# Two-stream transformer backbone with gated delta mixer, attention and feed-forward layers

A Trainium2 kernel in Tile, and a series of changes to it. Each change is traced through the code, then its result is given.

The kernel keeps the residual in `r` and its normalised transpose in `hi` and `lo`, and `mm3` forms a weight product from three F32R matmuls on high and low parts. `load_w` brings raw weights into two `wr` slots, and `split_w` turns them into `wh` and `wl` tiles. `ab_proj` walks a list of weight chunks with `need` and `chunk`, sends each projection through a PSUM bank, convolves the query, key and value ones, and builds the decay matrices in `ab_gram`. `ab_solve` inverts small triangular blocks on the vector engine while `ab_attn_proj` prepares queries, keys and values for the attention. Slots are granted per tag in code order, and semaphores made at build time order conflicting accesses to a tile, except between two TensorE instructions, which get queue order only.

## The inputs

The reference program's inputs, by name, type and shape:

~~~text
x: float32 [1, 256, 1024]
c: float32 [1, 1024]
ctx: float32 [1, 256, 1024]
c_ctx: float32 [1024]
ada_w: float32 [2, 1024, 9216]
ada_b: float32 [2, 9216]
ln_g: float32 [2, 3, 1024]
ln_b: float32 [2, 3, 1024]
ffn_w_gu: float32 [2, 2, 1024, 5632]
ffn_w_down: float32 [2, 2, 2816, 1024]
ab_w_in: float32 [1, 1024, 2832]
ab_conv_w: float32 [1, 5, 1536]
ab_a_log: float32 [1, 2, 4]
ab_dt_bias: float32 [1, 2, 4]
ab_gnorm: float32 [1, 128]
ab_sink: float32 [1, 8]
ab_w_out: float32 [1, 1024, 1024]
c_w_in: float32 [1, 1024, 1536]
c_q_norm: float32 [1, 128]
c_k_norm: float32 [1, 128]
c_w_out: float32 [1, 1024, 1024]
~~~

## The kernel

This version passes the check below. Parts that the changes do not touch are left out, as marked.

~~~python
from contextlib import ExitStack, contextmanager
import numpy as np
import concourse.bass as bass
import concourse.tile as tile
from concourse import mybir
from concourse._compat import with_exitstack
from concourse.masks import make_identity
F32 = mybir.dt.float32
F32R = mybir.dt.float32r
AF = mybir.ActivationFunctionType
ALU = mybir.AluOpType
AX = mybir.AxisListType
PSUM = bass.MemoryType.PSUM
DRAM = bass.MemoryType.DRAM
D = 1024
KD = 8
TOK = 512
LAT = 256
DFF = 2816
NFF = 22
HFF = 11
EPS = 1e-6
ALPHA = 4.0 ** 0.25
WR_BUFS = 2
CORE, EXT = 2, 4
LAT_TAGS = ("gu", "gu", "gu", "x")
class Backbone:
    def __init__(self, ctx, tc, io):
        self.ctx, self.tc, self.nc, self.io = ctx, tc, tc.nc, io
        pool = lambda name, bufs=1, **kw: ctx.enter_context(tc.tile_pool(name=name, bufs=bufs, **kw))
        self.pool = pool
        self.const = pool("const")
        self.res = pool("res")
        self.wts = pool("wts", reuse_waits="tile")
        self.dram = pool("dram", space=DRAM)
        self.chain, self.pending, self.ctx_tag, self.lnpool = None, None, "dn", None
        self.lat_tags = LAT_TAGS
    def new_ht(self):
        self.hi = self.res.tile([128, KD, TOK], F32R, tag="hthi", name="ht_hi")
        self.lo = self.res.tile([128, KD, TOK], F32R, tag="htlo", name="ht_lo")
    def phase_pool(self, name):
        return self.tc.tile_pool(name=name, bufs=1, reuse_waits="tile")
    @contextmanager
    def psum(self, **bufs):
        with self.tc.tile_pool(name="ps", bufs=1, space=PSUM, reuse_waits="tile") as self.ps:
            self.ps_bufs = bufs
            yield
    def bank(self, tag, name=None):
        return self.ps.tile([128, 512], F32, tag=tag, name=name or tag, bufs=self.ps_bufs[tag])
    def setup(self):
        nc, c, io = self.nc, self.const, self.io
        self.ident = c.tile([128, 128], F32, name="ident")
        make_identity(nc, self.ident)
        self.mhalf = c.tile([128, 16], F32, name="mhalf")
        nc.gpsimd.memset(self.mhalf, -0.5)
        self.phalf = c.tile([128, 16], F32, name="phalf")
        nc.gpsimd.memset(self.phalf, 0.5)
        self.st = c.tile([128, KD, 32], F32, name="st")
        nc.gpsimd.memset(self.st, 0.0)
        self.cols = c.tile([128, 18, KD, 2], F32, name="cols")
        self.lncol = c.tile([128, 2, 6, KD], F32, name="lncol")
        self.r = self.res.tile([128, 4, D], F32, tag="r", name="r")
        self.new_ht()
        self.gsc = self.dram.tile([6, 2, D], F32, name="gsc")
        cc = c.tile([16, 128], F32, name="cc")
# ... lines 66 to 73 left out
        lg = c.tile([96, 128], F32, name="lg")
# ... lines 75 to 79 left out
    def ada_steps(self, u, startup=False):
# ... lines 81 to 84 left out
        def begin():
            br = self.adp.tile([128, 512], F32, tag="br", name="br", bufs=1)
# ... lines 87 to 95 left out
        def step(k):
            if k == 0:
                begin()
            if startup and k >= 2 and k < 6:
                wa = self.wts.tile([128, 2048], F32, tag="wr", name="wa", bufs=WR_BUFS)
            else:
                wa = self.adp.tile([128, 2048], F32, tag="wa", name="wa", bufs=2)
# ... lines 103 to 120 left out
        def end():
            rows = self.adp.tile([128, 512], F32, tag="rows", name="rows", bufs=1)
# ... lines 123 to 143 left out
    def load_gate(self, sub, lat_only=False):
        nc = self.nc
        self.gate = self.row.tile([128, 2, D], F32, tag="gate", name="gate", bufs=1)
        for j in range(1 if lat_only else 2):
            nc.gpsimd.dma_start(
                out=self.gate[:, j, :], in_=self.gsc[sub, j, :].partition_broadcast(128)
            )
    def load_ln(self, sub):
        nc, io = self.nc, self.io
        l, s = divmod(sub, 3)
        self.lnr = (self.lnpool or self.row).tile([128, 2, D], F32, tag="gate", name="lnr", bufs=1)
# ... lines 155 to 157 left out
    def mod_cols(self, sub):
# ... lines 159 to 161 left out
        A = self.const.tile([128, KD, 2], F32, tag="mA", name="mA", bufs=2)
        B = self.const.tile([128, KD, 2], F32, tag="mB", name="mB", bufs=2)
# ... lines 164 to 203 left out
    def h32(self):
        if self.lnpool:
            return self.sp.tile([128, 1024], F32, tag="ws", name="h32", bufs=2)[:, 0:LAT]
        return self.row.tile([128, LAT], F32, tag="h32", name="h32", bufs=3)
    def norm_tb(self, tb):
        nc = self.nc
        x = self.r[:, tb, :]
        st = self.const.tile([128, 2, 6], F32, tag="bns", name="bns", bufs=4)
        for h in range(2):
            nc.vector.bn_stats(out=st[:, h, :], in_=x[:, h * 512:(h + 1) * 512])
        mv = self.const.tile([128, 4], F32, tag="mv", name="mv", bufs=4)
# ... lines 215 to 219 left out
        )
    def affine_tb(self, tb, after):
        nc = self.nc
        x = self.r[:, tb, :]
        i = nc.gpsimd.tensor_tensor(out=x, in0=x, in1=self.lnr[:, 0, :], op=ALU.mult)
        self.after(i, [after])
        nc.gpsimd.tensor_tensor(out=x, in0=x, in1=self.lnr[:, 1, :], op=ALU.add)
    def load_w(self, src, eng=None):
        a, b = src.shape[1], src.shape[2]
        t = self.wts.tile([128, 2048], F32, tag="wr", name="wr", bufs=WR_BUFS)
        v = t[:, 0:a * b].rearrange("p (a b) -> p a b", a=a)
        (eng or self.nc.sync).dma_start(out=v, in_=src)
        return v
    def split_w(self, raw, ext=False, eng=None):
        a, b = raw.shape[1], raw.shape[2]
        nc = self.nc
        x, bufs = ("e", EXT) if ext else ("c", CORE)
        pool = self.wts
        if ext not in (True, False):
            pool, x, bufs = ext, "", 2
        hi = pool.tile([128, 1024], F32R, tag="wh" + x, name="wh", bufs=bufs)
        lo = pool.tile([128, 1024], F32R, tag="wl" + x, name="wl", bufs=bufs)
        hv = hi[:, 0:a * b].rearrange("p (a b) -> p a b", a=a)
        lv = lo[:, 0:a * b].rearrange("p (a b) -> p a b", a=a)
        nc.scalar.activation(out=hv, in_=raw, func=AF.Copy)
        (eng or nc.vector).tensor_tensor(out=lv, in0=raw, in1=hv.bitcast(F32), op=ALU.subtract)
        return hv, lv
    def link(self, inst):
        if self.chain is not None:
            if self.chain:
                self.after(inst, self.chain[-1:])
            self.chain.append(inst)
    def mm3(self, out, lhs, rhs, start, stop):
        nc = self.nc
        self.link(nc.tensor.matmul(out=out, lhsT=lhs[0], rhs=rhs[0], start=start, stop=False))
        self.link(nc.tensor.matmul(out=out, lhsT=lhs[0], rhs=rhs[1], start=False, stop=False))
        self.link(nc.tensor.matmul(out=out, lhsT=lhs[1], rhs=rhs[0], start=False, stop=stop))
    def proj(self, pt, hv, lv, rg, m=128):
        t0, t1 = rg
        for k in range(KD):
            self.mm3(
                pt[0:m, t0:t1], (hv[:, k, 0:m], lv[:, k, 0:m]),
                (self.hi[:, k, t0:t1], self.lo[:, k, t0:t1]), k == 0, k == KD - 1,
            )
    def ffn(self, sub, tail, lat_only=False, fill=()):
# ... lines 265 to 268 left out
        NT = LAT if lat_only else TOK
        fill = list(fill)
        fp = self.fp
        raws = {}
        def weights(ch):
            p = ch // 2
            if p not in raws:
                raws.clear()
                raws[p] = [self.load_w(wgu[:, :, o + 256 * p:o + 256 * p + 256]) for o in (0, DFF)]
            cc = (ch % 2) * 128
            return [self.split_w(raws[p][q][:, :, cc:cc + 128], ch % 3 > 0) for q in range(2)]
        def evac(c, pts):
            sg = fp.tile([128, NT], F32, tag="sg", name="sg", bufs=2)
# ... lines 282 to 289 left out
        for n, (c0, c1) in enumerate(parts):
            h_hi = fp.tile([128, 8, NT], F32R, tag="hhi", name="hhi")
            h_lo = fp.tile([128, 8, NT], F32R, tag="hlo", name="hlo")
# ... lines 293 to 313 left out
    def down_weights(self, w, k0, k1, dh, plan):
# ... lines 315 to 320 left out
        return ws
    def down_begin(self, w, h_hi, h_lo, order):
        ws = self.down_weights(w, 0, 4, 0, "cc")
        pts = [self.bank("dn", f"pdn{t}") for t in range(4)]
        for t in order:
            for kc in range(4):
                sl = slice(t * 128, (t + 1) * 128)
                self.mm3(pts[t], (h_hi[:, kc, sl], h_lo[:, kc, sl]), ws[kc], kc == 0, False)
        return pts, order
# ... lines 330 to 361 left out
    def add_y(self, pt, t, dh, mul, first):
# ... lines 363 to 365 left out
        tm = self.row.tile([128, 512], F32, tag="tm", name="tm", bufs=2)
# ... lines 367 to 375 left out
    def load_x(self):
        nc, io = self.nc, self.io
        nc.scalar.dma_start(out=self.r[:, 0:2, :], in_=io["x"][0].rearrange("(t p) d -> p t d", p=128))
        nc.scalar.dma_start(out=self.r[:, 2:4, :], in_=io["ctx"][0].rearrange("(t p) d -> p t d", p=128))
    def boundary(self, sub, streams=(0, 1), affine=(0, 1)):
        def norm(half):
            for tb in (2 * half, 2 * half + 1):
                self.norm_tb(tb)
        def rows(last):
            self.load_ln(sub)
            for j in affine:
                for tb in (2 * j, 2 * j + 1):
                    self.affine_tb(tb, last)
        def context():
            norm(1)
            rows(self.transpose_tb(1))
# ... lines 392 to 407 left out
    def start_context(self):
        f, self.pending = self.pending, None
        if f:
            f()
    def finish(self, sub, out):
        nc = self.nc
        V = nc.vector
        def tail(tb, operands):
            if operands:
                return
            if tb == 0:
                self.load_ln(sub)
            x = self.r[:, tb, :]
            st = self.const.tile([128, 2, 6], F32, tag="bns", name="bns", bufs=4)
            for h in range(2):
                V.bn_stats(out=st[:, h, :], in_=x[:, h * 512:(h + 1) * 512])
            mv = self.const.tile([128, 4], F32, tag="mv", name="mv", bufs=4)
            V.bn_aggr(out=mv[:, 0:2], in_=st)
            V.tensor_scalar(out=mv[:, 2:3], in0=mv[:, 1:2], scalar1=EPS, scalar2=None, op0=ALU.add)
            nc.gpsimd.tensor_tensor(out=mv[:, 3:4], in0=mv[:, 2:3], in1=self.mhalf[:, 0:1], op=ALU.pow)
            V.scalar_tensor_tensor(
                out=x, in0=x, scalar=mv[:, 0:1], in1=self.lnr[:, 0, :], op0=ALU.subtract, op1=ALU.mult
            )
            for h in range(2):
                xh = x[:, h * 512:(h + 1) * 512]
                V.scalar_tensor_tensor(
                    out=xh, in0=xh, scalar=mv[:, 3:4], in1=self.lnr[:, 1, h * 512:(h + 1) * 512],
                    op0=ALU.mult, op1=ALU.add,
                )
                nc.sync.dma_start(out=out[0, tb * 128:(tb + 1) * 128, h * 512:(h + 1) * 512], in_=xh)
        return tail
    def ffn_phase(self, sub, fill=(), lat_only=False, pre=None, tail=None):
        with self.phase_pool("ada") as self.adp, self.phase_pool("ffn") as self.fp, self.phase_pool("row") as self.row, \
                self.psum(gu=3, x=1, dn=4):
            if pre:
                pre()
            self.ffn(sub, tail, lat_only, fill)
    def ab_setup(self):
        nc, io, c, P = self.nc, self.io, self.const, 128
        self.identR = c.tile([P, P], F32R, name="identR")
        nc.vector.tensor_copy(out=self.identR, in_=self.ident)
        self.maskR = c.tile([P, 2, P], F32R, name="maskR")
        self.tri = c.tile([P, 2, P], F32, name="tri")
        tmp = self.row.tile([P, 512], F32, tag="tm", name="tm", bufs=2)[:, 0:P]
# ... lines 452 to 463 left out
        self.ones = c.tile([P, P], F32, name="ones")
        nc.gpsimd.memset(self.ones, 1.0)
        self.sel = c.tile([64, 8], F32R, name="sel")
        V = nc.vector
# ... lines 468 to 470 left out
        cw = self.row.tile([P, 512], F32, tag="tm", name="tm", bufs=2)[0:60, 0:P]
# ... lines 472 to 474 left out
        self.cw = c.tile([P, 5, 12], F32, name="cwc")
        nc.vector.tensor_copy(out=self.cw.rearrange("p j k -> p (j k)"), in_=pt[:, 0:60])
        self.hd = c.tile([P, 2, 8], F32, name="hd")
        nc.gpsimd.dma_start(out=self.hd[:, 0], in_=io["ab_a_log"][0].rearrange("d h -> (d h)").partition_broadcast(P))
        nc.gpsimd.dma_start(out=self.hd[:, 1], in_=io["ab_dt_bias"][0].rearrange("d h -> (d h)").partition_broadcast(P))
        self.gn = c.tile([P, 1], F32, name="gn")
        nc.gpsimd.dma_start(out=self.gn, in_=io["ab_gnorm"][0].rearrange("(p o) -> p o", o=1))
        self.sink = c.tile([P, 8], F32, name="sink")
        nc.gpsimd.dma_start(out=self.sink, in_=io["ab_sink"][0].partition_broadcast(P))
    @contextmanager
    def temps(self, **bufs):
        with self.phase_pool("tmp") as self.tp:
            self.tp_bufs = bufs
            yield
    def tmp(self, tag):
        return self.tp.tile([128, 512], F32, tag=tag, name=tag, bufs=self.tp_bufs[tag])
    def sm(self, shape, name):
        return self.abc.tile(shape, F32, name=name)
    def ab_gates(self, w):
        nc, P = self.nc, 128
        sm = self.sm
        V = nc.vector
        sh = [P, 4, 8]
        bc = lambda v: v.unsqueeze(1).to_broadcast(sh)
        state = {}
        def project(hv, lv):
            pt = self.bank("g", "pg")
            self.proj(pt, hv, lv, (0, TOK), m=16)
            state["gf"] = self.tmp("m")[0:16, :]
            V.tensor_copy(out=state["gf"], in_=pt[0:16, :])
        def scalars():
            pt = self.bank("r", "pgt")
            for tb in range(4):
                nc.tensor.transpose(
                    out=pt[:, tb * 16:(tb + 1) * 16], in_=state["gf"][:, tb * P:(tb + 1) * P],
                    identity=self.ident[:16, :16],
                )
            gt = sm([P, 4, 16], "gt")
            V.tensor_copy(out=gt.rearrange("p a b -> p (a b)"), in_=pt[:, 0:64])
            y, u, s, q, beta, g = (sm(sh, n) for n in ("gy", "gu", "gs", "gq", "beta", "gg"))
            nc.scalar.activation(out=beta, in_=gt[:, :, 0:8], func=AF.Exp, scale=-1.0)
            V.tensor_tensor(out=y, in0=gt[:, :, 8:16], in1=bc(self.hd[:, 1]), op=ALU.add)
            V.scalar_tensor_tensor(out=u, in0=y, scalar=-1.0, in1=y, op0=ALU.mult, op1=ALU.min)
            nc.scalar.activation(out=u, in_=u, func=AF.Exp)
            ea = sm([P, 8], "ea")
            nc.scalar.activation(out=ea, in_=self.hd[:, 0], func=AF.Exp)
            V.tensor_scalar(out=beta, in0=beta, scalar1=1.0, scalar2=None, op0=ALU.add)
            V.reciprocal(out=beta, in_=beta)
            V.tensor_scalar(out=s, in0=u, scalar1=2.0, scalar2=None, op0=ALU.add)
            V.reciprocal(out=s, in_=s)
            V.tensor_tensor(out=s, in0=s, in1=u, op=ALU.mult)
            V.tensor_tensor(out=u, in0=s, in1=s, op=ALU.mult)
            V.tensor_scalar(out=q, in0=u, scalar1=1.0 / 19, scalar2=None, op0=ALU.mult)
            for n in (17, 15, 13, 11, 9, 7, 5, 3):
                V.scalar_tensor_tensor(out=q, in0=q, scalar=1.0 / n, in1=u, op0=ALU.add, op1=ALU.mult)
            V.scalar_tensor_tensor(out=q, in0=q, scalar=1.0, in1=s, op0=ALU.add, op1=ALU.mult)
            V.tensor_scalar(out=y, in0=y, scalar1=0.0, scalar2=None, op0=ALU.max)
            V.scalar_tensor_tensor(out=y, in0=q, scalar=2.0, in1=y, op0=ALU.mult, op1=ALU.add)
            V.scalar_tensor_tensor(out=g, in0=y, scalar=-1.0, in1=bc(ea), op0=ALU.mult, op1=ALU.mult)
            self.beta, state["g"] = beta, g
        def sums():
            g = state["g"]
            pt = self.bank("r", "pgc")
            for d in range(2):
                nc.tensor.matmul(
                    out=pt[:, d * 16:(d + 1) * 16], lhsT=self.tri[:, d], rhs=g[:, :, 4 * d:4 * d + 4],
                    start=True, stop=True,
                )
            nc.tensor.matmul(out=pt[:, 32:64], lhsT=self.ones, rhs=g, start=True, stop=True)
            self.gc, self.neggc = sm(sh, "gc"), sm(sh, "neggc")
            V.tensor_copy(
                out=self.gc.rearrange("p t (d h) -> p d t h", d=2),
                in_=pt[:, 0:32].rearrange("p (d t h) -> p d t h", d=2, t=4),
            )
            V.tensor_scalar(out=self.neggc, in0=self.gc, scalar1=-1.0, scalar2=None, op0=ALU.mult)
            self.egl, self.ekt, self.negegc = sm(sh, "egl"), sm(sh, "ekt"), sm(sh, "negegc")
            V.tensor_copy(out=self.egl, in_=pt[:, 32:64].rearrange("p (t u) -> p t u", t=4))
            V.tensor_tensor(out=self.ekt, in0=self.egl, in1=self.gc, op=ALU.subtract)
        def rows():
            pt = self.bank("r", "pgr")
            for tb in range(4):
                nc.tensor.transpose(
                    out=pt[0:8, tb * P:(tb + 1) * P], in_=self.gc[:, tb, :], identity=self.ident
                )
            self.gr = self.tp.tile([64, 512], F32R, tag="gr", name="gr", bufs=1)
            nc.gpsimd.memset(self.gr.bitcast(F32), 0.0)
            V.tensor_copy(out=self.gr[0:8, :], in_=pt[0:8, :])
            V.tensor_tensor(
                out=self.gr[32:40, :], in0=pt[0:8, :], in1=self.gr[0:8, :].bitcast(F32), op=ALU.subtract
            )
        def exps():
            nc.scalar.activation(out=self.egl, in_=self.egl, func=AF.Exp)
            nc.scalar.activation(out=self.ekt, in_=self.ekt, func=AF.Exp)
            nc.scalar.activation(out=self.negegc, in_=self.gc, func=AF.Exp)
            V.tensor_scalar(out=self.negegc, in0=self.negegc, scalar1=-1.0, scalar2=None, op0=ALU.mult)
            V.tensor_tensor(out=self.aek, in0=self.a2, in1=self.ekt, op=ALU.mult)
        return project, scalars, sums, rows, exps
    def ab_conv(self, pt, ch, dst):
        nc = self.nc
        a = self.tmp("cacc")
        w = lambda j: self.cw[:, j, ch:ch + 1]
        nc.scalar.activation(out=a, in_=pt, func=AF.Copy, scale=w(2))
        av = a.rearrange("p (s t) -> p s t", s=2)
        pv = pt.rearrange("p (s t) -> p s t", s=2)
        for j in (0, 1, 3, 4):
            o = j - 2
            t0, t1 = max(0, -o), LAT - max(0, o)
            nc.vector.scalar_tensor_tensor(
                out=av[:, :, t0:t1], in0=pv[:, :, t0 + o:t1 + o], scalar=w(j), in1=av[:, :, t0:t1],
                op0=ALU.mult, op1=ALU.add,
            )
        nc.scalar.activation(out=dst, in_=a, func=AF.Silu)
    def ab_tok(self, src, name):
        pt = self.bank("x", name)
        for tb in range(4):
            self.nc.tensor.transpose(
                out=pt[:, tb * 128:(tb + 1) * 128], in_=src[:, tb * 128:(tb + 1) * 128], identity=self.ident
            )
        return pt
    def ab_ssq(self, pt, out):
        nc = self.nc
        sq = self.tmp("sq")
        for tb in range(4):
            sl = slice(tb * 128, (tb + 1) * 128)
            nc.scalar.activation(out=sq[:, sl], in_=pt[:, sl], func=AF.Square, accum_out=out[:, tb:tb + 1])
    def ab_pow(self, out, in_, e):
        nc = self.nc
        n = int(np.prod(in_.shape[1:]))
        ex = {-0.5: self.mhalf, 0.5: self.phalf}[e]
        nc.gpsimd.tensor_tensor(out=out, in0=in_, in1=ex[:, 0:n].rearrange("p (t h) -> p t h", h=in_.shape[2]), op=ALU.pow)
    def ab_proj(self):
        nc, io, P = self.nc, self.io, 128
        V = nc.vector
        w = io["ab_w_in"][0].rearrange("(k p) f -> p k f", p=P)
        L = self.long
        self.skT = skT = L.tile([P, 4, TOK], F32, name="skT")
        self.sqT = sqT = L.tile([P, 2, 4, TOK], F32, name="sqT")
        self.skt = skt = L.tile([P, 4, 4, P], F32, name="skt")
# ... lines 613 to 621 left out
        def need(n):
            while len(ws) <= min(n, len(jobs) - 1):
                c0, ext = jobs[len(ws)]
                if c0 == 2816:
                    ws.append(self.split_w(self.load_w(w[:, :, c0:c0 + 16]), True))
                    continue
                p = c0 - (c0 % 256)
                if p not in raws:
                    raws.clear()
                    raws[p] = self.load_w(w[:, :, p:p + 256])
                eng = nc.gpsimd if c0 < 1280 or c0 >= 1792 and c0 < 2304 else None
                ws.append(self.split_w(raws[p][:, :, c0 - p:c0 - p + P], bool(ext), eng))
            return ws[min(n, len(jobs) - 1)]
        def chunk(n, tag="pm"):
            need(n + 1)
            pt = self.bank(tag, "pproj")
            self.proj(pt, *ws[n], (0, TOK))
            return pt
        def k_tok(h):
            pk = self.ab_tok(skT[:, h, :], "pkt")
            nc.scalar.activation(out=skt[:, :, h, :], in_=pk.rearrange("p (t x) -> p t x", t=4), func=AF.Copy)
            self.ab_ssq(pk, ssk[:, :, h])
        def q_tok(h):
            self.ab_ssq(self.ab_tok(sqT[:, 0, h, :], "pqt"), ssq[:, :, h])
        project, scalars, sums, rows, exps = self.ab_gates(w)
        self.rope = self.abc.tile([P, 2, 2, 32], F32, name="ropea")
        nc.gpsimd.dma_start(out=self.rope, in_=io["rope_a"].rearrange("(t p) c f -> p t c f", p=P))
        need(3)
        pts = []
        for n in range(4):
            pts.append(self.bank("r" if n > 1 else "pm", "pproj"))
            self.proj(pts[n], *ws[n], (0, LAT))
        self.start_context()
        nc.gpsimd.dma_start(out=self.xs, in_=self.r)
        for n in range(4):
            need(4 + n // 2)
            self.proj(pts[n], *ws[n], (LAT, TOK))
            self.ab_conv(pts[n], 4 + n, skT[:, n, :])
            if n:
                k_tok(n - 1)
        self.vt = vt = L.tile([P, 4, 4, P], F32, tag="gate", name="vt", bufs=1)
        project(*need(4))
        scalars()
        k_tok(3)
        V.tensor_scalar(out=ssk, in0=ssk, scalar1=EPS, scalar2=None, op0=ALU.add)
        self.ab_pow(rk, ssk, -0.5)
        self.ab_pow(rki, ssk, 0.5)
        for h in range(4):
            pt = chunk(5 + h, "pm" if h else "q")
            self.ab_conv(pt, h, sqT[:, 0, h, :])
            if h:
                q_tok(h - 1)
            if h == 0:
                sums()
                V.tensor_tensor(out=rk, in0=rk, in1=rk, op=ALU.mult)
                V.tensor_tensor(
                    out=self.a2.rearrange("p t (d h) -> p t d h", d=2),
                    in0=self.beta.rearrange("p t (d h) -> p t d h", d=2),
                    in1=rk.unsqueeze(2).to_broadcast([P, 4, 2, 4]), op=ALU.mult,
                )
            if h == 1:
                rows()
        for h in range(4):
            pt = chunk(9 + h)
            zt = self.tmp("m")
            nc.scalar.activation(out=zt, in_=pt, func=AF.Copy)
            nc.sync.dma_start(out=self.zscr[h], in_=zt)
            if h == 0:
                q_tok(3)
                V.tensor_scalar(out=ssq, in0=ssq, scalar1=EPS, scalar2=None, op0=ALU.add)
                exps()
            self.ab_gram(h)
        self.ab_pow(self.rq, ssq, -0.5)
        V.tensor_scalar(out=self.rq, in0=self.rq, scalar1=float(P) ** -0.5, scalar2=None, op0=ALU.mult)
        self.ab_solve_begin()
        vTs = []
        def v_tok(h):
            pv = self.ab_tok(vTs[h], "pvt")
            V.tensor_tensor(
                out=vt[:, :, h, :], in0=pv.rearrange("p (t x) -> p t x", t=4),
                in1=rki[:, :, h].unsqueeze(2).to_broadcast([P, 4, P]), op=ALU.mult,
            )
        for h in range(4):
            pt = chunk(13 + h)
            vTs.append(self.tmp("vT"))
            self.ab_conv(pt, 8 + h, vTs[h])
            zt = self.tmp("m")
            nc.sync.dma_start(out=zt, in_=self.zscr[h])
            nc.scalar.activation(out=zt, in_=zt, func=AF.Silu)
            nc.sync.dma_start(out=self.zscr[h], in_=zt)
            if h:
                v_tok(h - 1)
        return lambda: v_tok(3)
    def ab_gram(self, h):
        nc, P = self.nc, 128
        V = nc.vector
        skT, sqT = self.skT, self.sqT
        atp = self.wts.tile([P, 2, 4, P], F32R, tag="whe", name="AT", bufs=EXT).bitcast(F32)
        ptp = self.wts.tile([P, 2, 4, P], F32R, tag="wle", name="PT", bufs=EXT).bitcast(F32)
        for d in range(2):
            self.AT[4 * d + h], self.PT[4 * d + h] = atp[:, d], ptp[:, d]
        pG, pQ = self.bank("g", "pG"), self.bank("q", "pQ")
        for tb in range(4):
            sl = slice(tb * P, (tb + 1) * P)
            nc.tensor.matmul(out=pG[:, sl], lhsT=skT[:, h, sl], rhs=skT[:, h, sl], start=True, stop=True)
            nc.tensor.matmul(out=pQ[:, sl], lhsT=skT[:, h, sl], rhs=sqT[:, 0, h, sl], start=True, stop=True)
        prs = []
        for d in (1, 0):
            u = 4 * d + h
            pr = self.bank("r", "pr")
            prs.append(pr)
            nc.tensor.matmul(out=pr, lhsT=self.sel[:, u:u + 1].to_broadcast([64, P]), rhs=self.gr, start=True, stop=True)
            eg = self.tmp("sq")
            nc.scalar.activation(out=eg, in_=pr, func=AF.Exp)
            nc.gpsimd.tensor_tensor(out=sqT[:, d, h, :], in0=sqT[:, 0, h, :], in1=eg, op=ALU.mult)
        for d in (1, 0):
            u = 4 * d + h
            pr = prs[1 - d]
            nc.tensor.matmul(
                out=pr.rearrange("p (t x) -> p t x", t=4), lhsT=self.identR,
                rhs=self.maskR[:, d].unsqueeze(1).to_broadcast([P, 4, P]),
                start=False, stop=True, skip_group_check=True,
            )
            E = self.tmp("E")
            E3 = E.rearrange("p (t x) -> p t x", t=4)
            for tb in range(4):
                nc.scalar.activation(
                    out=E3[:, tb, :], in_=pr[:, tb * P:(tb + 1) * P], func=AF.Exp, bias=self.neggc[:, tb, u:u + 1]
                )
            for tb in range(4):
                V.scalar_tensor_tensor(
                    out=self.AT[u][:, tb, :], in0=pG[:, tb * P:(tb + 1) * P], scalar=self.a2[:, tb, u:u + 1],
                    in1=E3[:, tb, :], op0=ALU.mult, op1=ALU.mult,
                )
            V.tensor_tensor(out=self.PT[u].rearrange("p t x -> p (t x)"), in0=pQ, in1=E, op=ALU.mult)
            src = self.AT[u]
            if d == 1:
                sT = self.tmp("sT")
                V.transpose(out=sT, in_=src.rearrange("p t x -> p (t x)"))
                src = sT.rearrange("p (t x) -> p t x", t=4)
            for b in range(4):
                s32 = slice(32 * b, 32 * b + 32)
                nc.sync.dma_start(
                    out=self.scr_out[u, :, b].rearrange("t j i -> j t i"), in_=src[s32, :, s32]
                )
                nc.gpsimd.memset(self.AT[u][s32, :, s32], 0.0)
    def ab_solve_begin(self):
        nc, P = self.nc, 128
        W = self.sp.tile([P, 32, 32], F32, tag="ws", name="W", bufs=2)
        X = self.sp.tile([P, 32, 32], F32, tag="ws", name="X", bufs=2)
        nc.gpsimd.memset(X, 0.0)
        nc.gpsimd.memset(X.rearrange("p a b -> p (a b)")[:, ::33], 1.0)
        nc.sync.dma_start(out=W.rearrange("p a b -> p (a b)"), in_=self.scr_out.rearrange("u t b j i -> (u t b) (j i)"))
        self.W, self.X, self.solved = W, X, 0
    def ab_solve(self, n):
        nc, P = self.nc, 128
        V, W, X = nc.vector, self.W, self.X
        for j in range(self.solved, min(self.solved + n, 31)):
            m, k = j + 1, 31 - j
            pv = self.aw.tile([P, 256], F32, tag="prd", name="prd", bufs=1)[:, 0:m * k].rearrange("p (a b) -> p a b", a=m)
            V.tensor_tensor(
                out=pv, in0=X[:, 0:m, j:j + 1].to_broadcast([P, m, k]),
                in1=W[:, j:j + 1, j + 1:32].to_broadcast([P, m, k]), op=ALU.mult,
            )
            V.tensor_tensor(out=X[:, 0:m, j + 1:32], in0=X[:, 0:m, j + 1:32], in1=pv, op=ALU.subtract)
            self.solved = j + 1
            if j == 30:
                nc.sync.dma_start(
                    out=self.scr_in.rearrange("u t b j i -> (u t b) (j i)"), in_=X.rearrange("p a b -> p (a b)")
                )
    def ab_attn_proj(self, last):
        nc, io, P = self.nc, self.io, 128
        V = nc.vector
        w = io["ab_w_in"][0].rearrange("(k p) f -> p k f", p=P)
        ar = self.res.tile([P, 8, TOK], F32, tag="r", name="ar")
        self.qT, self.kz = ar[:, 0:4], ar[:, 4:8]
        self.va_tok = self.abc.tile([P, 4, 2, 64], F32, name="va_tok")
        rope = self.rope
        for v in range(4):
            z = slice(64, P) if v % 2 == 0 else slice(0, 64)
            nc.gpsimd.memset(self.kz[z, v, :], 0.0)
        tmp = lambda: self.aw.tile([P, 512], F32, tag="m", name="m", bufs=3)
        def rot(dst, src, tb, n):
            if tb >= 2:
                nc.scalar.activation(out=dst, in_=src, func=AF.Copy)
                return
            co, si = (rope[:, tb, i, :].unsqueeze(1).to_broadcast([P, n, 32]) for i in range(2))
            t = tmp()
            t1 = t[:, 0:32 * n].rearrange("p (h x) -> p h x", h=n)
            t2 = t[:, 256:256 + 32 * n].rearrange("p (h x) -> p h x", h=n)
            x1, x2 = src[:, :, 0:32], src[:, :, 32:64]
            V.tensor_tensor(out=t1, in0=x1, in1=co, op=ALU.mult)
            V.tensor_tensor(out=t2, in0=x2, in1=si, op=ALU.mult)
            V.tensor_tensor(out=dst[:, :, 0:32], in0=t1, in1=t2, op=ALU.subtract)
            V.tensor_tensor(out=t1, in0=x1, in1=si, op=ALU.mult)
            V.tensor_tensor(out=t2, in0=x2, in1=co, op=ALU.mult)
            V.tensor_tensor(out=dst[:, :, 32:64], in0=t1, in1=t2, op=ALU.add)
        def weights(p):
            raw = self.load_w(w[:, :, 256 * p:256 * p + 256])
            return [self.split_w(raw[:, 4 * x:4 * x + 4, :], self.aw if p == 0 else False) for x in range(2)]
        order = (2, 0, 1)
        ws = {2: weights(2)}
        done = [last]
        for n, p in enumerate(order):
            for tb in range(4):
                sl = slice(tb * P, (tb + 1) * P)
                if tb == 1 and n < 2:
                    ws[order[n + 1]] = weights(order[n + 1])
                pt = self.bank("pm", "pat")
                for k in range(KD):
                    hv, lv = ws[p][k // 4]
                    self.mm3(
                        pt[:, 0:256], (self.hi[:, k, sl], self.lo[:, k, sl]),
                        (hv[:, k % 4, :], lv[:, k % 4, :]), k == 0, k == KD - 1,
                    )
                if p < 2:
                    q = tmp()[:, 0:256]
                    rot(q.rearrange("p (h x) -> p h x", h=4), pt[:, 0:256].rearrange("p (h x) -> p h x", h=4), tb, 4)
                    def finish(p=p, sl=sl, q=q):
                        pq = self.bank("x", "pqT")
                        for c in range(2):
                            nc.tensor.transpose(
                                out=pq[:, c * P:(c + 1) * P], in_=q[:, c * P:(c + 1) * P], identity=self.ident
                            )
                        nc.scalar.activation(
                            out=self.qT[:, 2 * p:2 * p + 2, sl], in_=pq[:, 0:256].rearrange("p (c x) -> p c x", c=2),
                            func=AF.Copy,
                        )
                else:
                    nc.scalar.activation(
                        out=self.va_tok[:, tb].rearrange("p a b -> p (a b)"), in_=pt[:, P:2 * P], func=AF.Copy
                    )
                    t = tmp()[:, 0:P]
                    rot(t.rearrange("p (h x) -> p h x", h=2), pt[:, 0:P].rearrange("p (h x) -> p h x", h=2), tb, 2)
                    def finish(sl=sl, t=t):
                        pk = self.bank("x", "pkT")
                        nc.tensor.transpose(out=pk[:, 0:P], in_=t, identity=self.ident)
                        for v in range(4):
                            src = slice(64 * (v // 2), 64 * (v // 2) + 64)
                            dst = slice(64 * (v % 2), 64 * (v % 2) + 64)
                            if v % 3:
                                nc.scalar.activation(out=self.kz[dst, v, sl], in_=pk[src, 0:P], func=AF.Copy)
                            else:
                                V.tensor_copy(out=self.kz[dst, v, sl], in_=pk[src, 0:P])
                done.pop()()
                done.append(finish)
                self.ab_solve(3)
        self.ab_solve(31)
        done.pop()()
    def split_o(self, c, sl, src):
        nc = self.nc
        nc.scalar.activation(out=self.hi[:, c, sl], in_=src, func=AF.Copy)
        nc.vector.tensor_tensor(
            out=self.lo[:, c, sl], in0=src, in1=self.hi[:, c, sl].bitcast(F32), op=ALU.subtract
        )
    def attn_a(self):
        nc, P = self.nc, 128
        V = nc.vector
        items = [(tb, h) for tb in (2, 3, 0, 1) for h in range(8)]
        state = {}
        def scores(tb, h):
            sl = slice(tb * P, (tb + 1) * P)
            k0 = 0 if tb < 2 else LAT
            nk = TOK - k0
            s = self.bank("dn", "pS")[:, 0:nk]
            nc.tensor.matmul(
                out=s, lhsT=self.qT[:, h // 2, sl], rhs=self.kz[:, 2 * (h // 4) + h % 2, k0:TOK], start=True, stop=True
            )
            if tb < 2:
                m0 = P * (1 - tb)
                nc.tensor.matmul(
                    out=s[:, m0:m0 + P], lhsT=self.identR, rhs=self.maskR[:, 1 - tb],
                    start=False, stop=True, skip_group_check=True,
                )
            st = self.abc.tile([P, 8], F32, tag="ast", name="ast", bufs=6)
            V.tensor_reduce(out=st[:, 0:1], in_=s, axis=AX.X, op=ALU.max)
            V.scalar_tensor_tensor(
                out=st[:, 1:2], in0=st[:, 0:1], scalar=0.125, in1=self.sink[:, h:h + 1], op0=ALU.mult, op1=ALU.max
            )
            V.tensor_scalar(out=st[:, 2:3], in0=st[:, 1:2], scalar1=-1.0, scalar2=None, op0=ALU.mult)
            pe = self.tmp("pexp")[:, 0:nk]
            nc.scalar.activation(out=pe, in_=s, func=AF.Exp, scale=0.125, bias=st[:, 2:3], accum_out=st[:, 3:4])
            nc.scalar.activation(out=st[:, 4:5], in_=self.sink[:, h:h + 1], func=AF.Exp, bias=st[:, 2:3])
            V.tensor_tensor(out=st[:, 5:6], in0=st[:, 3:4], in1=st[:, 4:5], op=ALU.add)
            V.reciprocal(out=st[:, 6:7], in_=st[:, 5:6])
            V.tensor_scalar(out=pe, in0=pe, scalar1=st[:, 6:7], scalar2=None, op0=ALU.mult)
            state[tb, h] = (pe, nk // P, k0 // P)
        def turn(tb, h):
            pe, nb, b0 = state[tb, h]
            pP = self.bank("dn", "pP")
            for b in range(nb):
                nc.tensor.transpose(out=pP[:, b * P:(b + 1) * P], in_=pe[:, b * P:(b + 1) * P], identity=self.ident)
            pT = self.tmp("pT")[:, 0:nb * P]
            if h % 2:
                nc.scalar.activation(out=pT, in_=pP[:, 0:nb * P], func=AF.Copy)
            else:
                V.tensor_copy(out=pT, in_=pP[:, 0:nb * P])
            state[tb, h] = (pT, nb, b0)
        def values(tb, h):
            pT, nb, b0 = state.pop((tb, h))
            half, kv = h % 2, h // 4
            if half == 0:
                state["o"] = self.bank("dn", "pOa")
            pO = state["o"]
            for b in range(nb):
                nc.tensor.matmul(
                    out=pO[64 * half:64 * half + 64, 0:P], lhsT=self.va_tok[:, b0 + b, kv, :],
                    rhs=pT[:, b * P:(b + 1) * P], start=(b == 0), stop=(b == nb - 1),
                    tile_position=(0, 64 * half),
                )
            if half:
                self.split_o(h // 2, slice(tb * P, (tb + 1) * P), pO[:, 0:P])
        def slot(i):
            if i < 32:
                scores(*items[i])
            if 0 <= i - 2 < 32:
                turn(*items[i - 2])
            if 0 <= i - 3 < 32:
                values(*items[i - 3])
        return [lambda i=i: slot(i) for i in range(35)]
    def delta_inverse(self):
        nc, P = self.nc, 128
        V = nc.vector
        flat = lambda t: t.rearrange("p t x -> p (t x)")
        cube = lambda t: t.rearrange("p (t x) -> p t x", t=4)
        self.xv = self.tp.tile([P, 4, 512], F32, name="xv")
        nc.gpsimd.memset(self.xv, 0.0)
# ... lines 949 to 958 left out
        def begin(n):
# ... lines 960 to 970 left out
            N = self.tmp("va")
# ... lines 972 to 995 left out
    def delta_scan(self):
        nc, P = self.nc, 128
        V = nc.vector
# ... lines 999 to 1002 left out
        zero = self.abc.tile([P, P], F32R, name="zeroR")
# ... lines 1004 to 1037 left out
        def update(s, d):
# ... lines 1039 to 1041 left out
            if s < 3:
# ... lines 1043 to 1045 left out
                if s == 0:
                    Sd[d] = self.sp.tile([P, 2, TOK], F32, tag="ws", name=f"S{d}", bufs=2)
# ... lines 1048 to 1095 left out
    def delta_norm(self, tb, pO, state):
        nc, P = self.nc, 128
        V = nc.vector
# ... lines 1099 to 1101 left out
        st = self.abc.tile([P, 3, 4], F32, tag="dst", name="dst", bufs=2)
# ... lines 1103 to 1114 left out
    def delta_out(self, tb, state):
        nc, P = self.nc, 128
        V = nc.vector
# ... lines 1118 to 1130 left out
    def ab_phase(self, sub=1):
        tc, nc, io = self.tc, self.nc, self.io
        P = 128
        self.xs = self.dram.tile([P, 4, D], F32, name="xs")
        self.scr_out = self.dram.tile([8, 4, 4, 32, 32], F32, name="scr_out")
        self.scr_in = self.dram.tile([8, 4, 4, 32, 32], F32, name="scr_in")
        self.zscr = self.dram.tile([4, P, TOK], F32, name="zscr")
        wo = io["ab_w_out"][0].rearrange("(k p) f -> p k f", p=P)
        with ExitStack() as st:
            with self.phase_pool("abl") as self.long, self.phase_pool("abc") as self.abc, \
                    self.phase_pool("abs") as self.sp:
                with self.psum(pm=2, x=2, g=1, q=1, r=2):
                    self.ctx_tag, self.lnpool = "x", self.long
                    with self.temps(cacc=2, sq=2, vT=2, E=2, sT=1, m=2):
                        last = self.ab_proj()
                        self.ctx_tag, self.lnpool = "dn", None
                        last()
                    with self.phase_pool("aw") as self.aw:
                        self.ab_attn_proj(lambda: None)
                self.new_ht()
                st.enter_context(self.psum(O=2, sc=2, dn=4))
                with self.temps(z=2, va=2, o=3, pexp=3, pT=2):
                    att = self.attn_a()
                    inv = self.delta_inverse()
                    for i, f in enumerate(inv):
                        f()
                        if i % 2 and att:
                            att.pop(0)()
                    jobs, end = self.delta_scan()
# ... lines 1160 to 1169 left out
            with self.phase_pool("aor") as self.row:
                self.r = self.res.tile([P, 4, D], F32, tag="r", name="r")
# ... lines 1172 to 1176 left out
    def after(self, inst, others):
        ins = inst.ins
        for o in others:
            self.tc.add_manual_dep(
                ins, o.ins.name,
                mybir.DependencyInfo(mybir.DependencyClass.NoSync, mybir.DependencyReason.DATA),
                reason="activation table order",
            )
    def mixer_c(self):
        nc, io, P = self.nc, self.io, 128
        V = nc.vector
        w = io["c_w_in"][0].rearrange("(k p) f -> p k f", p=P)
        L = self.long
        qT = L.tile([P, 8, LAT], F32, name="qT")
        kT = L.tile([P, 2, TOK], F32, name="kT")
        vt = L.tile([P, 4, 2, P], F32, name="vtok")
        gam = L.tile([P, 2, P], F32, name="gam")
        nc.gpsimd.dma_start(out=gam[:, 0], in_=io["c_q_norm"][0].partition_broadcast(P))
        nc.gpsimd.dma_start(out=gam[:, 1], in_=io["c_k_norm"][0].partition_broadcast(P))
        rope = L.tile([P, 2, 2, 64], F32, name="ropec")
        nc.gpsimd.dma_start(out=rope, in_=io["rope_c"].rearrange("(t p) c f -> p t c f", p=P))
        def norm_rot(pt, tb, which):
            p3 = pt[:, 0:256].rearrange("p (h x) -> p h x", h=2)
            st = L.tile([P, 3, 2], F32, tag="cst", name="cst", bufs=4)
# ... lines 1201 to 1255 left out
        for h in range(8):
            kv = h // 4
            for tb in range(2):
# ... lines 1259 to 1261 left out
                st = L.tile([P, 4], F32, tag="cst2", name="cst2", bufs=4)
# ... lines 1263 to 1308 left out
INS = [
# ... lines 1310 to 1320 left out
def kernel(**inputs):
# ... lines 1322 to 1328 left out
    for name, a in data.items():
        arrays[f"in_{name}_dram"] = a
        io[name] = nc.dram_tensor(f"in_{name}_dram", a.shape, mybir.dt.from_np(a.dtype), kind="ExternalInput").ap()
    out = nc.dram_tensor("out_0_dram", (1, LAT, D), F32, kind="ExternalOutput").ap()
# ... lines 1333 to 1337 left out
~~~

## The check

Each version is built for the chip and then run in the instruction-level simulator with its race detector on. The run must end, and the outputs must be finite and agree with the reference within bounds. A version can fail by a data race (a PSUM bank conflict among them), a semaphore race, a deadlock, NaN or inf, wrong values, a read of memory that it has not written, or a refusal by the build. The simulator fills memory that was never written with NaN and refuses most reads of bytes that still belong to an earlier tile. Tile gives a tile its slot at its first write; tiles of one tag take their slots in the order in which the code first writes them, while other ready work may be reordered; a deadlock over slots is found when the kernel is built.

## Change 1, to the kernel above

~~~diff
--- before.py
+++ after.py
@@ -796,10 +796,11 @@
         ar = self.res.tile([P, 8, TOK], F32, tag="r", name="ar")
         self.qT, self.kz = ar[:, 0:4], ar[:, 4:8]
         self.va_tok = self.abc.tile([P, 4, 2, 64], F32, name="va_tok")
-        rope = self.rope
-        for v in range(4):
-            z = slice(64, P) if v % 2 == 0 else slice(0, 64)
-            nc.gpsimd.memset(self.kz[z, v, :], 0.0)
+        rope = self.aw.tile([P, 2, 2, 32], F32, name="ropea")
+        nc.gpsimd.dma_start(out=rope, in_=io["rope_a"].rearrange("(t p) c f -> p t c f", p=P))
+        kk = [self.aw.tile([P, 2, 2, P], F32, name=f"kk{i}") for i in range(2)]
+        for t in kk:
+            nc.gpsimd.memset(t, 0.0)
         tmp = lambda: self.aw.tile([P, 512], F32, tag="m", name="m", bufs=3)
         def rot(dst, src, tb, n):
             if tb >= 2:
@@ -851,18 +852,18 @@
                     nc.scalar.activation(
                         out=self.va_tok[:, tb].rearrange("p a b -> p (a b)"), in_=pt[:, P:2 * P], func=AF.Copy
                     )
-                    t = tmp()[:, 0:P]
-                    rot(t.rearrange("p (h x) -> p h x", h=2), pt[:, 0:P].rearrange("p (h x) -> p h x", h=2), tb, 2)
+                    t = kk[tb % 2]
+                    rot(t[:, :, 0, 0:64], pt[:, 0:P].rearrange("p (h x) -> p h x", h=2), tb, 2)
+                    nc.gpsimd.tensor_copy(out=t[:, :, 1, 64:128], in_=t[:, :, 0, 0:64])
                     def finish(sl=sl, t=t):
                         pk = self.bank("x", "pkT")
-                        nc.tensor.transpose(out=pk[:, 0:P], in_=t, identity=self.ident)
                         for v in range(4):
-                            src = slice(64 * (v // 2), 64 * (v // 2) + 64)
-                            dst = slice(64 * (v % 2), 64 * (v % 2) + 64)
-                            if v % 3:
-                                nc.scalar.activation(out=self.kz[dst, v, sl], in_=pk[src, 0:P], func=AF.Copy)
-                            else:
-                                V.tensor_copy(out=self.kz[dst, v, sl], in_=pk[src, 0:P])
+                            nc.tensor.transpose(
+                                out=pk[:, v * P:(v + 1) * P], in_=t[:, v // 2, v % 2, :], identity=self.ident
+                            )
+                        nc.scalar.activation(
+                            out=self.kz[:, :, sl], in_=pk.rearrange("p (v x) -> p v x", v=4), func=AF.Copy
+                        )
                 done.pop()()
                 done.append(finish)
                 self.ab_solve(3)
@@ -1141,7 +1142,7 @@
                     self.phase_pool("abs") as self.sp:
                 with self.psum(pm=2, x=2, g=1, q=1, r=2):
                     self.ctx_tag, self.lnpool = "x", self.long
-                    with self.temps(cacc=2, sq=2, vT=2, E=2, sT=1, m=2):
+                    with self.temps(cacc=2, sq=1, vT=2, E=2, sT=1, m=2):
                         last = self.ab_proj()
                         self.ctx_tag, self.lnpool = "dn", None
                         last()
~~~

The change builds `kz` by transposing zero-padded `kk` tiles, reloads the rope table into the `aw` pool, and gives the `sq` tag one buffer. Two things are to be checked: whether the transposed `kk` blocks give every `kz` variant its keys and zeros in the right halves, and whether one `sq` slot serves `ab_ssq` and `ab_gram` without a circular wait.

`rot` writes `t[:, :, 0, 0:64]` and the GPSIMD copy writes `t[:, :, 1, 64:128]`; the zeroed other halves are never overwritten. `finish` transposes `t[:, v // 2, v % 2, :]` into 128 columns of `pk`, four blocks in one 512-column bank. For even `v` the keys of head `v // 2` land on partitions 0 to 63 and zeros on 64 to 127; for odd `v` the halves swap. One copy fills `kz[:, :, sl]` on all partitions, and four token blocks cover its 512 columns. `kk[tb % 2]` is rewritten two blocks later, and `done.pop()()` emits its reader one block later, in front of that write.

In `ab_ssq` four Squares write `sq` and nothing reads it, so the slot is free after the fourth. In `ab_gram` each `eg` has one Exp as writer and one GPSIMD multiply as reader. The multiply for `d` = 1 needs `eg` and `sqT[:, 0, h, :]`. The one for `d` = 0 also waits for the `pQ` matmuls, issued earlier. Neither needs a later `sq` tile, so one slot passes along in code order.

Verdict: it passes the check.

Result: the version passed the check.

## Change 2, to the kernel above

~~~diff
--- before.py
+++ after.py
@@ -583,7 +583,7 @@
                 out=av[:, :, t0:t1], in0=pv[:, :, t0 + o:t1 + o], scalar=w(j), in1=av[:, :, t0:t1],
                 op0=ALU.mult, op1=ALU.add,
             )
-        nc.scalar.activation(out=dst, in_=a, func=AF.Silu)
+        return nc.scalar.activation(out=dst, in_=a, func=AF.Silu)
     def ab_tok(self, src, name):
         pt = self.bank("x", name)
         for tb in range(4):
@@ -629,7 +629,7 @@
                 if p not in raws:
                     raws.clear()
                     raws[p] = self.load_w(w[:, :, p:p + 256])
-                eng = nc.gpsimd if c0 < 1280 or c0 >= 1792 and c0 < 2304 else None
+                eng = nc.gpsimd if c0 < 1280 else None
                 ws.append(self.split_w(raws[p][:, :, c0 - p:c0 - p + P], bool(ext), eng))
             return ws[min(n, len(jobs) - 1)]
         def chunk(n, tag="pm"):
@@ -694,6 +694,8 @@
         self.ab_pow(self.rq, ssq, -0.5)
         V.tensor_scalar(out=self.rq, in0=self.rq, scalar1=float(P) ** -0.5, scalar2=None, op0=ALU.mult)
         self.ab_solve_begin()
+        self.ab_attn_begin()
+        self.ab_attn_proj((2,), None, lambda: self.tmp("m"))
         vTs = []
         def v_tok(h):
             pv = self.ab_tok(vTs[h], "pvt")
@@ -704,10 +706,12 @@
         for h in range(4):
             pt = chunk(13 + h)
             vTs.append(self.tmp("vT"))
-            self.ab_conv(pt, 8 + h, vTs[h])
+            i = self.ab_conv(pt, 8 + h, vTs[h])
+            self.after(i, [self.last_exp])
             zt = self.tmp("m")
             nc.sync.dma_start(out=zt, in_=self.zscr[h])
-            nc.scalar.activation(out=zt, in_=zt, func=AF.Silu)
+            i = nc.scalar.activation(out=zt, in_=zt, func=AF.Silu)
+            self.after(i, [self.last_exp])
             nc.sync.dma_start(out=self.zscr[h], in_=zt)
             if h:
                 v_tok(h - 1)
@@ -745,7 +749,7 @@
             E = self.tmp("E")
             E3 = E.rearrange("p (t x) -> p t x", t=4)
             for tb in range(4):
-                nc.scalar.activation(
+                self.last_exp = nc.scalar.activation(
                     out=E3[:, tb, :], in_=pr[:, tb * P:(tb + 1) * P], func=AF.Exp, bias=self.neggc[:, tb, u:u + 1]
                 )
             for tb in range(4):
@@ -789,18 +793,19 @@
                 nc.sync.dma_start(
                     out=self.scr_in.rearrange("u t b j i -> (u t b) (j i)"), in_=X.rearrange("p a b -> p (a b)")
                 )
-    def ab_attn_proj(self, last):
+    def ab_attn_begin(self):
+        nc, P = self.nc, 128
+        ar = self.res.tile([P, 8, TOK], F32, tag="r", name="ar")
+        self.qT, self.kz = ar[:, 0:4], ar[:, 4:8]
+        self.va_tok = self.abc.tile([P, 4, 2, 64], F32, name="va_tok")
+        for v in range(4):
+            z = slice(64, P) if v % 2 == 0 else slice(0, 64)
+            nc.gpsimd.memset(self.kz[z, v, :], 0.0)
+    def ab_attn_proj(self, order, pool, tmp):
         nc, io, P = self.nc, self.io, 128
         V = nc.vector
         w = io["ab_w_in"][0].rearrange("(k p) f -> p k f", p=P)
-        ar = self.res.tile([P, 8, TOK], F32, tag="r", name="ar")
-        self.qT, self.kz = ar[:, 0:4], ar[:, 4:8]
-        self.va_tok = self.abc.tile([P, 4, 2, 64], F32, name="va_tok")
         rope = self.rope
-        for v in range(4):
-            z = slice(64, P) if v % 2 == 0 else slice(0, 64)
-            nc.gpsimd.memset(self.kz[z, v, :], 0.0)
-        tmp = lambda: self.aw.tile([P, 512], F32, tag="m", name="m", bufs=3)
         def rot(dst, src, tb, n):
             if tb >= 2:
                 nc.scalar.activation(out=dst, in_=src, func=AF.Copy)
@@ -818,14 +823,13 @@
             V.tensor_tensor(out=dst[:, :, 32:64], in0=t1, in1=t2, op=ALU.add)
         def weights(p):
             raw = self.load_w(w[:, :, 256 * p:256 * p + 256])
-            return [self.split_w(raw[:, 4 * x:4 * x + 4, :], self.aw if p == 0 else False) for x in range(2)]
-        order = (2, 0, 1)
-        ws = {2: weights(2)}
-        done = [last]
+            return [self.split_w(raw[:, 4 * x:4 * x + 4, :], pool if p == 0 else False) for x in range(2)]
+        ws = {order[0]: weights(order[0])}
+        done = [lambda: None]
         for n, p in enumerate(order):
             for tb in range(4):
                 sl = slice(tb * P, (tb + 1) * P)
-                if tb == 1 and n < 2:
+                if tb == 1 and n + 1 < len(order):
                     ws[order[n + 1]] = weights(order[n + 1])
                 pt = self.bank("pm", "pat")
                 for k in range(KD):
@@ -865,8 +869,8 @@
                                 V.tensor_copy(out=self.kz[dst, v, sl], in_=pk[src, 0:P])
                 done.pop()()
                 done.append(finish)
-                self.ab_solve(3)
-        self.ab_solve(31)
+                if p < 2:
+                    self.ab_solve(4)
         done.pop()()
     def split_o(self, c, sl, src):
         nc = self.nc
@@ -1146,7 +1150,9 @@
                         self.ctx_tag, self.lnpool = "dn", None
                         last()
                     with self.phase_pool("aw") as self.aw:
-                        self.ab_attn_proj(lambda: None)
+                        self.ab_attn_proj(
+                            (0, 1), self.aw, lambda: self.aw.tile([P, 512], F32, tag="m", name="m", bufs=3)
+                        )
                 self.new_ht()
                 st.enter_context(self.psum(O=2, sc=2, dn=4))
                 with self.temps(z=2, va=2, o=3, pexp=3, pT=2):
~~~

The change runs the key and value part of `ab_attn_proj` inside `ab_proj`, before the last four chunks, and orders their Silu activations after `last_exp`. Two things are to be checked: whether both `split_w` calls of `weights(2)` can get `whc` and `wlc` slots given what `chunk(12)` prefetched, and whether two `m` slots suffice while `t` waits for `finish`.

`chunk(12)` calls `need(13)`, which splits the weight that `chunk(13)` reads. `ab_gram` asks for four `AT` and four `PT` tiles, all `EXT` = 4 slots of `whe` and `wle`, which leaves this weight `whc` and `wlc`, with `CORE` = 2 slots each. Its only reader, `proj` in `chunk(13)`, stands after `self.ab_attn_proj((2,), None, lambda: self.tmp("m"))`. `weights(2)` needs two more tiles of each tag: the half for `k` 0 to 3 takes the second slot, and the half for `k` 4 to 7 finds none.

The `pat` of block 0 takes one `pm` bank and stops at `k` = 4, without the second half. Block 1 takes the other bank and stops there too. Block 2 gets no bank, so the first half still has readers and keeps its slot. The `pproj` of `chunk(13)` is a later `pm` tile, so the prefetched weight keeps its slot as well. The second half waits for either slot, and both wait for it: the circle is closed.

`ab_attn_proj` writes no `m` tile, since `rot` reads a finished `pat`.

Verdict: it deadlocks.

Result: the version deadlocked.

~~~text
DeadlockException: Deadlock detected!
Tile r_6204 (needed by I-6205, InstDMACopy from kernel.py::1178) is waiting for a slot of tag 'r' (without tag= or offset=, a tile's tag is its name) of pool 'res' (bufs=1); all of that tag's slots are held by ar_4019.
Tile wr_4224 (needed by I-4225, InstDMACopy from kernel.py::231) is waiting for a slot of tag 'wr' (without tag= or offset=, a tile's tag is its name) of pool 'wts' (bufs=2); all of that tag's slots are held by wr_3916, wr_4025.
Tile wh_4031 (needed by I-4033, InstActivation from kernel.py::244) is waiting for a slot of tag 'whc' of pool 'wts' (bufs=2); all of that tag's slots are held by wh_3918, wh_4027.
Tile pat_4109 (needed by I-4110, InstMatmult from kernel.py::254) is waiting for a slot of tag 'pm' of pool 'ps' (bufs=2); all of that tag's slots are held by pat_4035, pat_4069.
[cut]
~~~

## Change 3, on top of change 1

~~~diff
--- before.py
+++ after.py
@@ -230,7 +230,7 @@
         v = t[:, 0:a * b].rearrange("p (a b) -> p a b", a=a)
         (eng or self.nc.sync).dma_start(out=v, in_=src)
         return v
-    def split_w(self, raw, ext=False, eng=None):
+    def split_w(self, raw, ext=False):
         a, b = raw.shape[1], raw.shape[2]
         nc = self.nc
         x, bufs = ("e", EXT) if ext else ("c", CORE)
@@ -242,7 +242,7 @@
         hv = hi[:, 0:a * b].rearrange("p (a b) -> p a b", a=a)
         lv = lo[:, 0:a * b].rearrange("p (a b) -> p a b", a=a)
         nc.scalar.activation(out=hv, in_=raw, func=AF.Copy)
-        (eng or nc.vector).tensor_tensor(out=lv, in0=raw, in1=hv.bitcast(F32), op=ALU.subtract)
+        nc.vector.tensor_tensor(out=lv, in0=raw, in1=hv.bitcast(F32), op=ALU.subtract)
         return hv, lv
     def link(self, inst):
         if self.chain is not None:
@@ -498,12 +498,12 @@
         bc = lambda v: v.unsqueeze(1).to_broadcast(sh)
         state = {}
         def project(hv, lv):
-            pt = self.bank("g", "pg")
+            pt = self.bank("x", "pg")
             self.proj(pt, hv, lv, (0, TOK), m=16)
             state["gf"] = self.tmp("m")[0:16, :]
             V.tensor_copy(out=state["gf"], in_=pt[0:16, :])
         def scalars():
-            pt = self.bank("r", "pgt")
+            pt = self.bank("x", "pgt")
             for tb in range(4):
                 nc.tensor.transpose(
                     out=pt[:, tb * 16:(tb + 1) * 16], in_=state["gf"][:, tb * P:(tb + 1) * P],
@@ -534,7 +534,7 @@
             self.beta, state["g"] = beta, g
         def sums():
             g = state["g"]
-            pt = self.bank("r", "pgc")
+            pt = self.bank("x", "pgc")
             for d in range(2):
                 nc.tensor.matmul(
                     out=pt[:, d * 16:(d + 1) * 16], lhsT=self.tri[:, d], rhs=g[:, :, 4 * d:4 * d + 4],
@@ -551,7 +551,7 @@
             V.tensor_copy(out=self.egl, in_=pt[:, 32:64].rearrange("p (t u) -> p t u", t=4))
             V.tensor_tensor(out=self.ekt, in0=self.egl, in1=self.gc, op=ALU.subtract)
         def rows():
-            pt = self.bank("r", "pgr")
+            pt = self.bank("x", "pgr")
             for tb in range(4):
                 nc.tensor.transpose(
                     out=pt[0:8, tb * P:(tb + 1) * P], in_=self.gc[:, tb, :], identity=self.ident
@@ -594,9 +594,8 @@
     def ab_ssq(self, pt, out):
         nc = self.nc
         sq = self.tmp("sq")
-        for tb in range(4):
-            sl = slice(tb * 128, (tb + 1) * 128)
-            nc.scalar.activation(out=sq[:, sl], in_=pt[:, sl], func=AF.Square, accum_out=out[:, tb:tb + 1])
+        nc.scalar.activation(out=sq, in_=pt, func=AF.Square)
+        nc.vector.tensor_reduce(out=out, in_=sq.rearrange("p (t x) -> p t x", t=4), axis=AX.X, op=ALU.add)
     def ab_pow(self, out, in_, e):
         nc = self.nc
         n = int(np.prod(in_.shape[1:]))
@@ -629,8 +628,7 @@
                 if p not in raws:
                     raws.clear()
                     raws[p] = self.load_w(w[:, :, p:p + 256])
-                eng = nc.gpsimd if c0 < 1280 or c0 >= 1792 and c0 < 2304 else None
-                ws.append(self.split_w(raws[p][:, :, c0 - p:c0 - p + P], bool(ext), eng))
+                ws.append(self.split_w(raws[p][:, :, c0 - p:c0 - p + P], bool(ext)))
             return ws[min(n, len(jobs) - 1)]
         def chunk(n, tag="pm"):
             need(n + 1)
@@ -671,7 +669,7 @@
             self.ab_conv(pt, h, sqT[:, 0, h, :])
             if h:
                 q_tok(h - 1)
-            if h == 0:
+            if h == 1:
                 sums()
                 V.tensor_tensor(out=rk, in0=rk, in1=rk, op=ALU.mult)
                 V.tensor_tensor(
@@ -679,7 +677,7 @@
                     in0=self.beta.rearrange("p t (d h) -> p t d h", d=2),
                     in1=rk.unsqueeze(2).to_broadcast([P, 4, 2, 4]), op=ALU.mult,
                 )
-            if h == 1:
+            if h == 2:
                 rows()
         for h in range(4):
             pt = chunk(9 + h)
@@ -689,10 +687,10 @@
             if h == 0:
                 q_tok(3)
                 V.tensor_scalar(out=ssq, in0=ssq, scalar1=EPS, scalar2=None, op0=ALU.add)
+                self.ab_pow(self.rq, ssq, -0.5)
+                V.tensor_scalar(out=self.rq, in0=self.rq, scalar1=float(P) ** -0.5, scalar2=None, op0=ALU.mult)
                 exps()
             self.ab_gram(h)
-        self.ab_pow(self.rq, ssq, -0.5)
-        V.tensor_scalar(out=self.rq, in0=self.rq, scalar1=float(P) ** -0.5, scalar2=None, op0=ALU.mult)
         self.ab_solve_begin()
         vTs = []
         def v_tok(h):
@@ -761,7 +759,7 @@
                 src = sT.rearrange("p (t x) -> p t x", t=4)
             for b in range(4):
                 s32 = slice(32 * b, 32 * b + 32)
-                nc.sync.dma_start(
+                (nc.sync if b % 2 else nc.gpsimd).dma_start(
                     out=self.scr_out[u, :, b].rearrange("t j i -> j t i"), in_=src[s32, :, s32]
                 )
                 nc.gpsimd.memset(self.AT[u][s32, :, s32], 0.0)
@@ -778,7 +776,7 @@
         V, W, X = nc.vector, self.W, self.X
         for j in range(self.solved, min(self.solved + n, 31)):
             m, k = j + 1, 31 - j
-            pv = self.aw.tile([P, 256], F32, tag="prd", name="prd", bufs=1)[:, 0:m * k].rearrange("p (a b) -> p a b", a=m)
+            pv = self.sp.tile([P, 256], F32, tag="prd", name="prd", bufs=1)[:, 0:m * k].rearrange("p (a b) -> p a b", a=m)
             V.tensor_tensor(
                 out=pv, in0=X[:, 0:m, j:j + 1].to_broadcast([P, m, k]),
                 in1=W[:, j:j + 1, j + 1:32].to_broadcast([P, m, k]), op=ALU.mult,
~~~

The change moves the gate tiles to the `x` banks, runs `sums`, `rows` and the `rq` work at other points, reduces `sq` on the vector engine, splits the `scr_out` stores over two queues, and takes `prd` from `sp`. Two things are to be checked: whether each `x` tile is freed independently of later ones, and whether the `W` load and `AT` memsets follow the stores they depend on.

After three `pkt` tiles, the `x` tiles in code order are `pg`, `pgt`, `pkt`, `pqt`, `pgc`, `pqt`, `pgr` and two `pqt`. Copies drain `pg` into `gf`, `pgt` into `gt`, and `pgc` into `self.gc` and `self.egl`; a copy and a subtraction drain `pgr` into `self.gr`. `pgt` reads `gf`, `pgc` reads `g`, `pgr` reads `self.gc`: all earlier results. `pkt` and `pqt` use the one `sq` slot, which `tensor_reduce` frees after its own Square. No bank waits for a later one. `a2` and `gr` are written in the first `h` loop, before `exps()` and `ab_gram(0)`; the `rq` work stands after `q_tok(3)`, which fills the last part of `ssq`.

There are 8 × 4 = 32 stores, 16 per queue. The Trainium skill, "DMA: Bandwidth & Descriptors", gives no order between DMAs except the full semaphore count. All stores write the tile `scr_out`, and the `W` load reads all of it, so it waits for every completion. For `d` = 0 the memset overlaps the `AT` block that a store reads and waits for that store; for `d` = 1 the store reads `sT`, and the memset follows `V.transpose`.

`prd` is written and then read on the vector engine, with `sp` open throughout.

Verdict: it passes the check.

Result: the version passed the check.

## Change 4, to the kernel above

~~~diff
--- before.py
+++ after.py
@@ -583,7 +583,7 @@
                 out=av[:, :, t0:t1], in0=pv[:, :, t0 + o:t1 + o], scalar=w(j), in1=av[:, :, t0:t1],
                 op0=ALU.mult, op1=ALU.add,
             )
-        nc.scalar.activation(out=dst, in_=a, func=AF.Silu)
+        return nc.scalar.activation(out=dst, in_=a, func=AF.Silu)
     def ab_tok(self, src, name):
         pt = self.bank("x", name)
         for tb in range(4):
@@ -629,11 +629,11 @@
                 if p not in raws:
                     raws.clear()
                     raws[p] = self.load_w(w[:, :, p:p + 256])
-                eng = nc.gpsimd if c0 < 1280 or c0 >= 1792 and c0 < 2304 else None
+                eng = nc.gpsimd if c0 < 1280 else None
                 ws.append(self.split_w(raws[p][:, :, c0 - p:c0 - p + P], bool(ext), eng))
             return ws[min(n, len(jobs) - 1)]
         def chunk(n, tag="pm"):
-            need(n + 1)
+            need(n + (n != 12))
             pt = self.bank(tag, "pproj")
             self.proj(pt, *ws[n], (0, TOK))
             return pt
@@ -694,6 +694,8 @@
         self.ab_pow(self.rq, ssq, -0.5)
         V.tensor_scalar(out=self.rq, in0=self.rq, scalar1=float(P) ** -0.5, scalar2=None, op0=ALU.mult)
         self.ab_solve_begin()
+        self.ab_attn_begin()
+        self.ab_attn_proj((2,), None, lambda: self.tmp("m"))
         vTs = []
         def v_tok(h):
             pv = self.ab_tok(vTs[h], "pvt")
@@ -704,10 +706,12 @@
         for h in range(4):
             pt = chunk(13 + h)
             vTs.append(self.tmp("vT"))
-            self.ab_conv(pt, 8 + h, vTs[h])
+            i = self.ab_conv(pt, 8 + h, vTs[h])
+            self.after(i, [self.last_exp])
             zt = self.tmp("m")
             nc.sync.dma_start(out=zt, in_=self.zscr[h])
-            nc.scalar.activation(out=zt, in_=zt, func=AF.Silu)
+            i = nc.scalar.activation(out=zt, in_=zt, func=AF.Silu)
+            self.after(i, [self.last_exp])
             nc.sync.dma_start(out=self.zscr[h], in_=zt)
             if h:
                 v_tok(h - 1)
@@ -745,7 +749,7 @@
             E = self.tmp("E")
             E3 = E.rearrange("p (t x) -> p t x", t=4)
             for tb in range(4):
-                nc.scalar.activation(
+                self.last_exp = nc.scalar.activation(
                     out=E3[:, tb, :], in_=pr[:, tb * P:(tb + 1) * P], func=AF.Exp, bias=self.neggc[:, tb, u:u + 1]
                 )
             for tb in range(4):
@@ -789,18 +793,19 @@
                 nc.sync.dma_start(
                     out=self.scr_in.rearrange("u t b j i -> (u t b) (j i)"), in_=X.rearrange("p a b -> p (a b)")
                 )
-    def ab_attn_proj(self, last):
+    def ab_attn_begin(self):
+        nc, P = self.nc, 128
+        ar = self.res.tile([P, 8, TOK], F32, tag="r", name="ar")
+        self.qT, self.kz = ar[:, 0:4], ar[:, 4:8]
+        self.va_tok = self.abc.tile([P, 4, 2, 64], F32, name="va_tok")
+        for v in range(4):
+            z = slice(64, P) if v % 2 == 0 else slice(0, 64)
+            nc.gpsimd.memset(self.kz[z, v, :], 0.0)
+    def ab_attn_proj(self, order, pool, tmp):
         nc, io, P = self.nc, self.io, 128
         V = nc.vector
         w = io["ab_w_in"][0].rearrange("(k p) f -> p k f", p=P)
-        ar = self.res.tile([P, 8, TOK], F32, tag="r", name="ar")
-        self.qT, self.kz = ar[:, 0:4], ar[:, 4:8]
-        self.va_tok = self.abc.tile([P, 4, 2, 64], F32, name="va_tok")
         rope = self.rope
-        for v in range(4):
-            z = slice(64, P) if v % 2 == 0 else slice(0, 64)
-            nc.gpsimd.memset(self.kz[z, v, :], 0.0)
-        tmp = lambda: self.aw.tile([P, 512], F32, tag="m", name="m", bufs=3)
         def rot(dst, src, tb, n):
             if tb >= 2:
                 nc.scalar.activation(out=dst, in_=src, func=AF.Copy)
@@ -818,14 +823,13 @@
             V.tensor_tensor(out=dst[:, :, 32:64], in0=t1, in1=t2, op=ALU.add)
         def weights(p):
             raw = self.load_w(w[:, :, 256 * p:256 * p + 256])
-            return [self.split_w(raw[:, 4 * x:4 * x + 4, :], self.aw if p == 0 else False) for x in range(2)]
-        order = (2, 0, 1)
-        ws = {2: weights(2)}
-        done = [last]
+            return [self.split_w(raw[:, 4 * x:4 * x + 4, :], pool if p == 0 else False) for x in range(2)]
+        ws = {order[0]: weights(order[0])}
+        done = [lambda: None]
         for n, p in enumerate(order):
             for tb in range(4):
                 sl = slice(tb * P, (tb + 1) * P)
-                if tb == 1 and n < 2:
+                if tb == 1 and n + 1 < len(order):
                     ws[order[n + 1]] = weights(order[n + 1])
                 pt = self.bank("pm", "pat")
                 for k in range(KD):
@@ -865,8 +869,8 @@
                                 V.tensor_copy(out=self.kz[dst, v, sl], in_=pk[src, 0:P])
                 done.pop()()
                 done.append(finish)
-                self.ab_solve(3)
-        self.ab_solve(31)
+                if p < 2:
+                    self.ab_solve(4)
         done.pop()()
     def split_o(self, c, sl, src):
         nc = self.nc
@@ -1146,7 +1150,9 @@
                         self.ctx_tag, self.lnpool = "dn", None
                         last()
                     with self.phase_pool("aw") as self.aw:
-                        self.ab_attn_proj(lambda: None)
+                        self.ab_attn_proj(
+                            (0, 1), self.aw, lambda: self.aw.tile([P, 512], F32, tag="m", name="m", bufs=3)
+                        )
                 self.new_ht()
                 st.enter_context(self.psum(O=2, sc=2, dn=4))
                 with self.temps(z=2, va=2, o=3, pexp=3, pT=2):
~~~

The change runs the key and value part of `ab_attn_proj` inside `ab_proj`, skips the weight prefetch in `chunk(12)`, and orders later Silu activations after `last_exp`. Two things are to be checked: whether the `whc`, `wlc` and `wr` slots can be granted in code order through `weights(2)` and `need(14)`, and whether two `m` slots suffice while `t` waits for `finish`.

`chunk(12)` calls `need(12)`, which `chunk(11)` has already served, so it splits nothing. At `weights(2)` every earlier weight has its `proj` in front, and every earlier raw tile its splits. The raw tile therefore gets one of two `wr` slots, and the two halves get the two `whc` and `wlc` slots. `ab_gram` asks for all `EXT` = 4 slots of `whe` and `wle`, so jobs 13 and 14 use the core pair. `need(14)` follows the four `pat` blocks; its tiles wait for the halves' last matmuls, which wait for neither job.

Block 0 fills both `m` slots with `rot`'s own tile and `t`. In block 1 `rot`'s tile takes its predecessor's slot, free after the last add, and `t` waits for block 0's `t`. The reader of that one, the transpose in `finish`, needs an `x` bank and no `m` tile. Blocks 2 and 3 only copy.

`last_exp` stands before the Silu activations, so its edges close no circle. Eight calls of `ab_solve(4)` allow 32 steps for 31.

Verdict: it passes the check.

Result: the version passed the check.
